# A change to a kernel

A Trainium2 kernel in Tile. Each change is traced through the code before it is run; then its result is given, and at the end why.

## The inputs

From the reference program:

~~~python
D_MODEL = 1024
BATCH = 1
SEQ = 512
DEPTH = 1
M_HEADS = 4
M_DV = 128
M_DQK = 64
M_CHUNK = 64
M_CONV = 4
A_HEADS = 8
A_DH = 64
IDX_HEADS = 8
IDX_DIM = 64
TOPK_MAX = 256
Q_BLOCK = 128
REL_BUCKETS = 32
REL_MAX_DIST = 128
D_FF = 2816
FFN_CONV = 3
EPS = 1e-6
M_WIDTH = M_HEADS * M_DV
A_WIDTH = A_HEADS * A_DH
D_MIX = M_WIDTH + A_WIDTH
IN_SIZES = (M_HEADS * M_DQK, M_HEADS * M_DQK, M_WIDTH, M_WIDTH, M_HEADS, M_HEADS,
            A_WIDTH, A_WIDTH, A_WIDTH, IDX_HEADS * IDX_DIM, IDX_DIM, IDX_HEADS)
D_IN = 2 * M_HEADS * M_DQK + 2 * M_WIDTH + 2 * M_HEADS + 3 * A_WIDTH + IDX_HEADS * IDX_DIM + IDX_DIM + IDX_HEADS
kernel_name = 'hymba_mlstm_dsa_convffn'
_first_inputs = setup_inputs
_narrow_inputs = setup_inputs
~~~

The reference program's inputs, by name, type and shape:

~~~text
x: float32 [1, 512, 1024]
norm_mix: float32 [1, 1024]
w_in: float32 [1, 1024, 3664]
mlstm_conv_w: float32 [1, 4, 512]
mlstm_conv_b: float32 [1, 512]
i_bias: float32 [1, 4]
f_bias: float32 [1, 4]
mlstm_norm: float32 [1, 512]
idx_k_norm: float32 [1, 64]
rel_bias: float32 [32, 8]
w_out: float32 [1, 1024, 1024]
norm_ffn: float32 [1, 1024]
w_up: float32 [1, 1024, 5632]
ffn_conv_w: float32 [1, 3, 5632]
ffn_conv_b: float32 [1, 5632]
w_down: float32 [1, 2816, 1024]
norm_final: float32 [1024]
~~~

## The kernel

This version passes the check below. Parts that the changes do not touch are left out, as marked.

~~~python
from collections import deque
from contextlib import ExitStack
import numpy as np
import concourse.bass as bass
import concourse.tile as tile
from concourse import mybir
from concourse._compat import with_exitstack
F32 = mybir.dt.float32
F32R = mybir.dt.float32r
BF = mybir.dt.bfloat16
AF = mybir.ActivationFunctionType
OP = mybir.AluOpType
S, D, DFF, NB = 512, 1024, 2816, 4
EPS = 1e-6
BIG = 1.0e30
MASKED = -2.0e38
TAKEN = -3.0e38
def bcast_rows(ap, n, p=128, off=0):
    return bass.AP(tensor=ap.tensor, offset=ap.offset + off, ap=[[0, p], [1, n]])
def merge(main, *sides, later=None):
    order = [((i + 0.5) / len(main), 0, i, f) for i, f in enumerate(main)]
    for n, (a, b, steps) in enumerate(sides):
        cost = [getattr(f, "cost", 1.0) for f in steps]
        at = np.cumsum(cost) - 0.5 * np.array(cost)
        order += [(a + (b - a) * at[i] / sum(cost), n + 1, i, f) for i, f in enumerate(steps)]
    for _, _, _, f in sorted(order, key=lambda z: z[:3]):
        g = later.popleft() if later else None
        f()
        if g:
            g()
@with_exitstack
def hybrid_layer(ctx: ExitStack, tc: tile.TileContext, a, out):
    nc = tc.nc
    ctx.enter_context(tc.manual_schedule())
    consts = ctx.enter_context(tc.tile_pool(name="consts", bufs=1))
    wp = ctx.enter_context(tc.tile_pool(name="weights", bufs=2))
    big = ctx.enter_context(tc.tile_pool(name="big", bufs=1))
    small = ctx.enter_context(tc.tile_pool(name="small", bufs=2))
    ps = ctx.enter_context(tc.tile_pool(name="ps", bufs=2, space=bass.MemoryType.PSUM))
    dram = ctx.enter_context(tc.tile_pool(name="dram", bufs=1, space=bass.MemoryType.DRAM))
    small.tile([128, 88], F32, name="pad", bufs=1)
    att = ExitStack()
    ap = att.enter_context(tc.tile_pool(name="att", bufs=1))
    def bank(tag):
        return ps.tile([128, 512], F32, name="bank_" + tag, tag=tag, bufs={"mm": 2, "lg": 3, "tp": 2, "av": 1}[tag])
    mm_tags = ["mm"]
    def mm_bank():
        mm_tags.append(mm_tags.pop(0))
        return bank(mm_tags[-1])
    raws, subs, nload, nsplit, first_down = [], [], [0], [0], []
    def add_raw(pieces, cuts, place=None):
        raws.append([pieces, place])
        for view, shape in cuts:
            subs.append([len(raws) - 1, view, shape, None])
    def load_to(n):
        while nload[0] < min(n, len(raws)):
            i = nload[0]
            raw = raws[i][1]
            if callable(raw):
                raws[i][1] = raw = raw()
            elif raw is None:
                raws[i][1] = raw = wp.tile([128, 2048], F32, name="raw", tag="raw", bufs=2)
            for dst, src in raws[i][0](raw):
                nc.sync.dma_start(dst, src)
            nload[0] += 1
    later = deque()
    def merged(main, *sides):
        merge(main, *sides, later=later)
        while later:
            later.popleft()()
    def split_to(n):
        while nsplit[0] < min(n, len(subs)):
            split_next()
    def split_soon(n):
        for i in range(nsplit[0], min(n, len(subs))):
            later.append(lambda i=i: split_to(i + 1))
    def split_next():
        i = nsplit[0]
# ... lines 79 to 82 left out
        hi = wp.tile([128, 1024], F32R, name="whi", tag="whi", bufs=4)
        lo = wp.tile([128, 1024], F32R, name="wlo", tag="wlo", bufs=4)
        hv = hi[:, :cnt].rearrange("p (a b) -> p a b", a=shape[0])
        lv = lo[:, :cnt].rearrange("p (a b) -> p a b", a=shape[0])
        split(hv, lv, src, nc.gpsimd if i in on_pool else None)
        subs[i][3] = (hv, lv)
        nsplit[0] += 1
        if i + 1 < len(subs) and subs[i + 1][0] != r:
            load_to(r + (5 if i + 1 >= first_down[0] else 3))
    def split(hv, lv, src, eng=None):
        nc.scalar.activation(hv, src, AF.Copy)
        (eng or nc.vector).tensor_tensor(lv, src, hv.bitcast(F32), OP.subtract)
    def cols(w, ncol, c0, width=256):
        def pieces(raw):
            dst = raw[:, :8 * width].rearrange("p (k c) -> p k c", k=8)
            src = bass.AP(tensor=w.tensor, offset=w.offset + c0, ap=[[ncol, 128], [128 * ncol, 8], [1, width]])
            return [(dst, src)]
        return pieces
    def fm_cut(j, width=256):
        return (lambda raw: raw[:, :8 * width].rearrange("p (k c) -> p k c", k=8)[:, :, j * 128:(j + 1) * 128], (8, 128))
    def tm_cut(j):
        return (lambda raw: raw.rearrange("p (k c) -> p k c", k=8)[:, 4 * j:4 * j + 4, :], (4, 256))
    def row_cut(j):
        return (lambda raw: raw[:, j * 1024:(j + 1) * 1024].rearrange("p (a b) -> p a b", a=2), (2, 512))
    def rows(w, k0):
        v = w.rearrange("o (k p) c -> (o k) p c", p=128)
        return lambda raw: [(raw.rearrange("p (k c) -> p k c", k=2), v[k0:k0 + 2].rearrange("k p c -> p k c"))]
    w_in, DIN, NF = a["w_in"], 3664, DFF // 128
    def first_pieces(raw):
        own = ((0, 2568, 256), (256, 3592, 72), (328, 1536, 8))
        def piece(c, c0, n, k0, k1):
            return raw[:, k0:k1, c:c + n], bass.AP(tensor=w_in.tensor, offset=w_in.offset + c0 + k0 * 128 * DIN,
                                                   ap=[[DIN, 128], [128 * DIN, k1 - k0], [1, n]])
        return [piece(c, c0, n, 0, 3) for c, c0, n in own] + [(x[1], x_in[1])] + [piece(0, 2568, 256, 3, 6)] + [
            piece(c, c0, n, 3, 8) for c, c0, n in own[1:]] + [piece(0, 2568, 256, 6, 8)]
    first_raw = ap.tile([128, 8, 336], F32, name="first_raw", tag="T", bufs=1)
    add_raw(first_pieces, [(lambda raw, k=k, n=n: raw[:, k:k + n, :], (n, 336)) for k, n in ((0, 3), (3, 3), (6, 2))],
            first_raw)
    for c0 in (3080, 3336):
        add_raw(cols(w_in, DIN, c0), [fm_cut(0), fm_cut(1)])
    for c0 in (1544, 1800, 2056, 2312):
        add_raw(cols(w_in, DIN, c0), [fm_cut(0), fm_cut(1)])
    add_raw(cols(w_in, DIN, 2824), [tm_cut(0), tm_cut(1)])
    for c0 in (0, 256):
        add_raw(cols(w_in, DIN, c0), [fm_cut(0), fm_cut(1)])
    for c0 in (512, 768, 1024, 1280):
        add_raw(cols(w_in, DIN, c0), [tm_cut(0), tm_cut(1)])
    for k0 in (4, 6, 0, 2):
        add_raw(rows(a["w_out"], k0), [row_cut(0), row_cut(1)])
    for c2 in range(NF // 2):
        raws.append([cols(a["w_up"], 2 * DFF, c2 * 256), None])
        raws.append([cols(a["w_up"], 2 * DFF, DFF + c2 * 256), None])
        for j in range(2):
            for r in (len(raws) - 2, len(raws) - 1):
                subs.append([r, *fm_cut(j), None])
    HF = NF // 2
    cut2 = [(k, min(2, HF - k)) for k in range(0, HF, 2)]
    tq = [dram.tile([128, 4, n, 512], F32, name=f"tq{j}") for j, (k, n) in enumerate(cut2)]
    wd = a["w_down"].rearrange("o (k p) c -> (o k) p c", p=128)
    halfbufs = []
    def half_place(i):
        def f():
            if i % 4 in (0, 2) and i < 4:
                halfbufs.append(wp.tile([128, 2048], F32, name="raw", tag="raw", bufs=2))
            return halfbufs[i % 4 // 2][:, i % 2 * 1024:(i % 2 + 1) * 1024]
        return f
    first_down.append(len(subs))
    for i, (q, f2, d2) in enumerate(((None, 0, 0), (None, 1, 0), (3, 0, 0), (0, 0, 0), (1, 0, 0), (None, 1, 1), (2, 0, 0))):
        for j, (k, n) in enumerate(cut2):
            src = (tq[j][:, q] if q is not None else
                   wd[f2 * HF + k:f2 * HF + k + n, :, d2 * 512:(d2 + 1) * 512].rearrange("k p c -> p k c"))
            view = lambda raw, n=n: raw[:, :n * 512].rearrange("p (k c) -> p k c", k=n)
# ... lines 155 to 157 left out
    def take(n=1):
        i = sub_i[0]
        sub_i[0] += n
        split_to(i + n)
        split_soon(i + n + min(look[0], 4 - n))
        return [subs[j][3] for j in range(i, i + n)]
    def mm3(ps_, lh, ll, rh, rl, first, last):
        nc.tensor.matmul(ps_, lh, rh, start=first, stop=False)
        nc.tensor.matmul(ps_, lh, rl, start=False, stop=False)
        nc.tensor.matmul(ps_, ll, rh, start=False, stop=last)
    def fm_steps(act, evac, cols_=128, tok=((0, 512),)):
        st = {}
        def open_():
            (st["w"],) = take()
            st["ps"] = mm_bank()[:cols_, :]
        def part(t0, t1, k0, k1):
            wh, wl = st["w"]
            for k in range(k0, k1):
                mm3(st["ps"][:, t0:t1], wh[:, k, :], wl[:, k, :], act[0][:, k, t0:t1], act[1][:, k, t0:t1],
                    k == 0, k == 7)
        steps = []
        for t0, t1 in tok:
            n = 2 if t1 - t0 > 256 else 4
            for k in range(0, 8, n):
                steps.append(lambda t0=t0, t1=t1, k=k, n=n: part(t0, t1, k, k + n))
# ... lines 183 to 187 left out
    def tm_steps(act, evac):
        st = {}
        steps = []
        def part(t, j):
# ... lines 192 to 197 left out
            for i in range(4):
                k = 4 * j + i
                ah, al = act[0][:, k, sl], act[1][:, k, sl]
                nc.tensor.matmul(st["ps"], ah, wh[:, i, :], start=(k == 0), stop=False)
                nc.tensor.matmul(st["ps"], al, wh[:, i, :], start=False, stop=False)
                nc.tensor.matmul(st["ps"], ah, wl[:, i, :], start=False, stop=(k == 7))
            if j == 1:
                evac(t, st["ps"])
# ... lines 206 to 210 left out
    x = [big.tile([128, D], F32, name=f"x{t}") for t in range(NB)]
    early = big.tile([128, 8 * S], F32, name="early", tag="B0")
    qv = big.tile([128, 8, S], F32, name="qv", tag="B1")
# ... lines 214 to 221 left out
    cw = consts.tile([128, 5, 4], F32)
    fw = consts.tile([128, 4, 44], F32)
    gate_b = consts.tile([128, 2, 4], F32)
    gidx = consts.tile([128, 64], F32)
    gml = big.tile([128, 512], F32, name="gml", tag="gain0")
    cds = big.tile([64, 512], F32R, name="cds", tag="gain1")
# ... lines 228 to 237 left out
    ones = consts.tile([128, 128], F32)
    nc.vector.memset(ones, 1.0)
    ident = consts.tile([128, 128], F32)
# ... lines 241 to 243 left out
    mhalf = consts.tile([128, 8], F32)
# ... lines 245 to 248 left out
    def gains(row):
        g = [big.tile([128, 512], F32, name="gain", tag=f"gain{i}") for i in range(2)]
        for i in range(2):
            nc.gpsimd.dma_start(g[i], bcast_rows(row, 512, off=i * 512))
        return g
    def rsqrt_mean(dst, ss, n):
        w = ss.shape[-1]
        nc.gpsimd.tensor_scalar(dst, ss, 1.0 / n, EPS, op0=OP.mult, op1=OP.add)
        nc.gpsimd.tensor_tensor(dst, dst, mhalf[:, :w], OP.pow)
    def to_features(src, hv, lv, t):
        for half in range(2):
            pt = bank("tp")
            for j in range(4):
                c = half * 4 + j
                nc.tensor.transpose(pt[:, j * 128:(j + 1) * 128], src[:, c * 128:(c + 1) * 128], ident)
            sl = slice(t * 128, (t + 1) * 128)
            split(hv[:, half * 4:half * 4 + 4, sl], lv[:, half * 4:half * 4 + 4, sl],
                  pt.rearrange("p (j c) -> p j c", j=4))
    hh = ap.tile([128, 8, S], F32R, name="hh", tag="A", bufs=2)
    hl = ap.tile([128, 8, S], F32R, name="hl", tag="A", bufs=2)
# ... lines 269 to 272 left out
    mq = ap.tile([128, 2, S], F32, name="mq")
    mk = ap.tile([128, 2, S], F32, name="mk")
    def norm_sq(t):
        ss = small.tile([128, 1], F32, name="ss", bufs=4)
        rs_in[t] = r = small.tile([128, 1], F32, name="r", bufs=4)
# ... lines 278 to 282 left out
        s2 = small.tile([128, 1], F32, name="ss", bufs=4)
# ... lines 284 to 288 left out
    def norm_stt(t):
        xn = xns[t] = ap.tile([128, D], F32, name="xn", tag="w5k", bufs=2)
        for hf in range(2):
            cs = slice(hf * 512, (hf + 1) * 512)
            nc.vector.scalar_tensor_tensor(xn[:, cs], x[t][:, cs], rs_in[t], pgm[hf], op0=OP.mult, op1=OP.mult)
    H = (hh, hl)
    iqS = ap.tile([128, 8, 384], F32R, name="iqS", tag="T", bufs=1)
    def to_iq(c):
        def evac(pz):
            for h, a_, b_ in ((2 * c, slice(0, 64), slice(64, 128)), (2 * c + 1, slice(64, 128), slice(0, 64))):
                nc.scalar.activation(iqS[a_, h, :], pz[a_, 128:], AF.Copy)
                nc.vector.tensor_tensor(iqS[b_, h, :], pz[a_, 128:], iqS[a_, h, :].bitcast(F32), OP.subtract)
        return evac
    misc = ap.tile([128, NB, 80], F32, name="misc")
# ... lines 303 to 338 left out
    tri_u = consts.tile([128, 128], F32)
    tri_l = consts.tile([128, 128], F32)
    identb = consts.tile([128, 128], BF)
    causal = consts.tile([128, 128], BF)
    skew = dram.tile([8, 640], F32, name="skew")
    def params_consts():
        nc.gpsimd.memset(tri_u, 0.0)
        nc.gpsimd.affine_select(out=tri_u, in_=tri_u, compare_op=OP.is_gt, fill=1.0, base=0,
                                pattern=[[-1, 128]], channel_multiplier=1)
        nc.gpsimd.memset(tri_l, 1.0)
        nc.gpsimd.affine_select(out=tri_l, in_=tri_l, compare_op=OP.is_gt, fill=0.0, base=0,
                                pattern=[[-1, 128]], channel_multiplier=1)
        nc.gpsimd.memset(causal, 0.0)
        nc.gpsimd.affine_select(out=causal, in_=causal, compare_op=OP.is_ge, fill=-BIG, base=0,
                                pattern=[[-1, 128]], channel_multiplier=1)
        nc.vector.tensor_copy(identb, ident)
    def params_bias():
        rrow = early[64:72, 0:640]
        for c0, c1 in ((0, 512), (512, 640)):
            pr = bank("tp")
            nc.tensor.matmul(pr[:8, :c1 - c0], rbs, oh[:, c0:c1], start=True, stop=True)
            nc.vector.tensor_copy(rrow[:, c0:c1], pr[:8, :c1 - c0])
        nc.gpsimd.dma_start(skew, rrow)
    bias = {}
    def params_bias2():
        bias["T"] = T = ap.tile([128, 8, 512], F32, name="T", tag="T", bufs=1)
        nc.gpsimd.dma_start(T, bass.AP(tensor=skew.tensor, offset=skew.offset, ap=[[1, 128], [640, 8], [1, 512]]))
    def backwards(v):
        (p, _), (step, n) = v.ap
        return bass.AP(tensor=v.tensor, offset=v.offset + (n - 1) * step, ap=[[p, 128], [-step, n]])
    def params_conv():
        pc = bank("tp")
        nc.tensor.transpose(pc[:, :20], crow, ident[:20, :20])
        nc.vector.tensor_copy(cw.rearrange("p a b -> p (a b)"), pc[:, :20])
        pf = bank("tp")
        for j in range(4):
            nc.tensor.transpose(pf[:, j * 44:(j + 1) * 44], frow[:, j, :], ident[:44, :44])
        nc.vector.tensor_copy(fw.rearrange("p a b -> p (a b)"), pf[:, :176])
    ikn = ap.tile([128, NB, 128], F32, name="ikn", tag="wB", bufs=3)
    ikh = ap.tile([128, S], F32R, name="ikh", tag="Q", bufs=2)
    ikl = ap.tile([128, S], F32R, name="ikl", tag="Q", bufs=2)
    iw = ap.tile([128, NB, 8], F32, name="iw")
    def misc_a():
        ssk = small.tile([128, NB], F32, name="ssk")
        for t in range(NB):
            nc.scalar.activation(ikn[:, t, :64], misc[:, t, :64], AF.Square, accum_out=ssk[:, t:t + 1])
        rk = small.tile([128, NB], F32, name="rk")
        rsqrt_mean(rk, ssk, 64)
        nc.vector.tensor_scalar(iw, misc[:, :, 64:72], float(np.float32(8 ** -0.5)), None, op0=OP.mult)
        for t in range(NB):
            for d in range(2):
                nc.vector.scalar_tensor_tensor(ikn[:, t, d * 64:(d + 1) * 64], misc[:, t, :64], rk[:, t:t + 1], gidx,
                                               op0=OP.mult, op1=OP.mult)
    def misc_b():
        pk = bank("tp")
        for t in range(NB):
            nc.tensor.transpose(pk[:, t * 128:(t + 1) * 128], ikn[:, t, :], ident)
        split(ikh, ikl, pk)
    score = {t: ap.tile([128, (t + 1) * 128], F32, name=f"score{t}") for t in range(1, NB)}
    def idx_steps():
        items = [(t, h) for h in range(8) for t in range(1, NB)]
        st = {}
        def step(i):
            if i < len(items):
# ... lines 403 to 405 left out
                q_ = iqS[:, h, (t - 1) * 128:t * 128]
                nc.tensor.matmul(st[i][:, :w], q_, ikh[:, :w], start=True, stop=False)
                nc.tensor.matmul(st[i][:, :w], q_, ikl[:, :w], start=False, stop=True)
            if 0 <= i - 1 < len(items):
                t, h = items[i - 1]
                w = (t + 1) * 128
                rl = ap.tile([128, 512], F32, name="rl", tag="wA", bufs=3)
                nc.scalar.activation(rl[:, :w], st.pop(i - 1)[:, :w], AF.Relu, scale=0.125)
                st["r", i - 1] = rl
            if i >= 2:
# ... lines 416 to 418 left out
                if h == 0:
                    nc.vector.tensor_scalar(acc[:, :w - 128], rl[:, :w - 128], iw[:, t, 0:1], None, op0=OP.mult)
                    nc.vector.scalar_tensor_tensor(acc[:, w - 128:w], rl[:, w - 128:w], iw[:, t, 0:1], causal,
                                                   op0=OP.mult, op1=OP.add)
                else:
                    nc.vector.scalar_tensor_tensor(acc[:, :w], rl[:, :w], iw[:, t, h:h + 1], acc[:, :w],
                                                   op0=OP.mult, op1=OP.add)
        return [lambda i=i: step(i) for i in range(len(items) + 2)]
    keep = {t: ap.tile([128, (t + 1) * 128], BF, name=f"keep{t}") for t in range(1, NB)}
    def top_steps(t):
        w = (t + 1) * 128
        acc = score[t][:, :w]
        m8 = {}
        def largest():
            m8[0] = small.tile([128, 8], F32, name="m8")
            nc.vector.max(m8[0], acc)
        def strike():
            nc.vector.match_replace(acc, m8[0], acc, TAKEN)
        def fin():
            nc.vector.tensor_scalar(keep[t][:, :w], acc, TAKEN, -BIG, op0=OP.not_equal, op1=OP.mult)
        return [largest, strike] * 16 + [fin]
    ig = ap.tile([128, NB, 4], F32, name="ig")
    lf = ap.tile([128, NB, 4], F32, name="lf")
    gs = ap.tile([128, NB, 4], F32, name="gs")
    rc = ap.tile([128, 4, NB, 4], F32, name="rc")
    pick = ap.tile([64, 4], F32R, name="pick")
    em = ap.tile([128, NB, 4], F32, name="em")
    G = {}
    rowsp = []
    def flat(v):
        return v.rearrange("p t h -> p (t h)")
    def gate_1():
        nc.gpsimd.tensor_scalar(cds.rearrange("p (t c) -> p t c", t=NB), ident[:64, None, :].to_broadcast([64, NB, 128]), 0.0, None,
                                op0=OP.mult)
        nc.vector.tensor_tensor(pick, ident[:64, 0:4], ident[:64, 32:36], OP.add)
        G["fp"], G["ey"], G["u1"], G["lu"], G["ru"] = (small.tile([128, NB, 4], F32, name=n)
                                                       for n in ("fp", "ey", "u1", "lu", "ru"))
        fp, ey = G["fp"], G["ey"]
        nc.vector.tensor_tensor(ig, misc[:, :, 72:76], gate_b[:, 0:1, :].to_broadcast([128, NB, 4]), OP.add)
        nc.vector.tensor_tensor(fp, misc[:, :, 76:80], gate_b[:, 1:2, :].to_broadcast([128, NB, 4]), OP.add)
        nc.vector.scalar_tensor_tensor(ey, fp, -1.0, fp, op0=OP.mult, op1=OP.min)
        nc.scalar.activation(ey, ey, AF.Exp)
    def gate_2():
        u1, ey, lu, ru = G["u1"], G["ey"], G["lu"], G["ru"]
        nc.vector.tensor_scalar(u1, ey, 1.0, None, op0=OP.add)
        nc.scalar.activation(lu, u1, AF.Ln)
        nc.vector.reciprocal(ru, u1)
        nc.vector.tensor_scalar(u1, u1, -1.0, None, op0=OP.add)
        nc.vector.tensor_tensor(ey, ey, u1, OP.subtract)
        nc.vector.tensor_tensor(ey, ey, ru, OP.mult)
    def gate_3():
        lu = G["lu"]
        nc.vector.tensor_tensor(lu, lu, G["ey"], OP.add)
        nc.vector.scalar_tensor_tensor(lf, G["fp"], 0.0, lu, op0=OP.min, op1=OP.subtract)
    def gate_4():
        pg = bank("tp")
        nc.tensor.matmul(pg[:, 0:16], tri_u, flat(lf), start=True, stop=True)
        nc.tensor.matmul(pg[:, 16:32], tri_l, flat(lf), start=True, stop=True)
        nc.tensor.matmul(pg[:, 32:48], ones, flat(lf), start=True, stop=True)
        nc.vector.tensor_copy(flat(gs), pg[:, 32:48])
        nc.vector.scalar_tensor_tensor(flat(rc[:, 0]), pg[:, 0:16], -1.0, flat(ig), op0=OP.mult, op1=OP.add)
        nc.vector.tensor_tensor(flat(rc[:, 1]), pg[:, 16:32], flat(ig), OP.add)
        nc.vector.tensor_tensor(rc[:, 2, 0:2], rc[:, 1, 0:2], gs[:, 1:3], OP.add)
        nc.vector.tensor_tensor(rc[:, 3, 0:1], rc[:, 2, 0:1], gs[:, 2:3], OP.add)
    def gate_5():
        two = ap.tile([4, 2, NB, 128], F32, name="rows2", tag="w5k", bufs=2)
        rowsp.extend([two[:, 0], two[:, 1]])
        pl = bank("tp")
        for t in range(NB):
            nc.tensor.transpose(pl[:4, t * 128:(t + 1) * 128], lf[:, t, :], ident)
        nc.scalar.activation(flat(rowsp[0]), pl[:4, :], AF.Copy)
    def gate_6():
        pb, pi = bank("tp"), bank("tp")
        for t in range(NB):
            nc.tensor.transpose(pi[:4, t * 128:(t + 1) * 128], ig[:, t, :], ident)
        for t in range(NB):
            nc.tensor.matmul(pb[:4, t * 128:(t + 1) * 128], lf[:, t, :], tri_u, start=True, stop=True)
        m, m2 = flat(rowsp[1]), flat(rowsp[0])
        nc.vector.tensor_tensor_scan(m, m2, pi[:4, :], 0.0, OP.add, OP.max)
        nc.vector.tensor_tensor(m2, pb[:4, :], m, OP.subtract)
        split(cds[0:4, :], cds[32:36, :], m2)
        G["m"] = rowsp[1]
    def gate_7():
        pm2 = bank("tp")
        for t in range(NB):
            nc.tensor.matmul(pm2[:, t * 4:(t + 1) * 4], G["m"][:, t, :], ident[:4, :4], start=True, stop=True)
        nc.scalar.activation(flat(em), pm2[:, :16], AF.Exp, scale=-1.0)
# ... lines 506 to 513 left out
    kS = big.tile([128, 8, S], F32R, name="kS", tag="B0")
    def to_aq(c):
        return lambda pz: nc.scalar.activation(aqT[:, c, :], pz, AF.Copy, scale=0.125)
    def to_ak(c):
        def evac(pz):
            k_ = ap.tile([128, S], F32, name="k_", tag="wB", bufs=3)
            nc.scalar.activation(k_, pz, AF.Copy)
            for h, a_, b_ in ((2 * c, slice(0, 64), slice(64, 128)), (2 * c + 1, slice(64, 128), slice(0, 64))):
                nc.scalar.activation(kS[a_, h, :], k_[a_, :], AF.Copy)
                (nc.gpsimd if h < 5 else nc.vector).tensor_tensor(kS[b_, h, :], k_[a_, :], kS[a_, h, :].bitcast(F32),
                                                                    OP.subtract)
        return evac
    def to_av(c2):
        return lambda t, pz: nc.scalar.activation(av[:, t, c2 * 256:(c2 + 1) * 256], pz, AF.Copy)
    ha, rsum, pout = {}, {}, {}
    qlz = ap.tile([128, 2, 2, 128], F32R, name="ql")
    def zeros():
        nc.gpsimd.tensor_scalar(qlz.rearrange("p a b c -> p (a b) c"), ident[:, None, :].to_broadcast([128, 4, 128]), 0.0,
                                None, op0=OP.mult)
    def att_steps(ts):
        items = [(t, h) for t in ts for h in range(8)]
        n = len(items)
        lg, ll, lp, qp = {}, {}, {}, {}
        def queries(j):
            t, g = divmod(j, 2)
            qd = ap.tile([128, 2, 2, 128], F32R, name="qd", tag="Q", bufs=2)
            src = aqT[:, 2 * g:2 * g + 2, t * 128:(t + 1) * 128]
            for i, a_, b_ in ((0, slice(0, 64), slice(64, 128)), (1, slice(64, 128), slice(0, 64))):
                nc.scalar.activation(qd[a_, :, i, :], src[a_], AF.Copy)
                nc.gpsimd.tensor_copy(qd[b_, :, i, :], src[a_])
            qp[j] = qd
        def second(p):
            t, c = divmod(p, 4)
            src = aqT[:, c, t * 128:(t + 1) * 128]
            for i, a_ in ((0, slice(0, 64)), (1, slice(64, 128))):
                nc.vector.tensor_tensor(qlz[a_, p % 2, i, :], src[a_], qp[p // 2][a_, c % 2, i, :].bitcast(F32), OP.subtract)
        def step(i):
            if i % 4 == 1 and i // 4 + 1 < n // 4:
                queries(i // 4 + 1)
            if i < n:
# ... lines 554 to 557 left out
                qd = qp[i // 4]
                nc.tensor.matmul(lg[i][:, :w2], qd[:, h // 2 % 2, h % 2, :], kS[:, h, :w2], start=True, stop=False)
                nc.tensor.matmul(lg[i][:, :w2], qlz[:, i // 2 % 2, h % 2, :], kS[:, h, :w2], start=False, stop=t >= 3)
                if t < 3:
                    nc.tensor.matmul(lg[i][:, :w2], identb, keep[t] if t else causal[:, None, :].to_broadcast([128, 2, 128]),
                                     start=False, stop=True)
            if 0 <= i - 3 < n:
                t, h = items[i - 3]
# ... lines 566 to 570 left out
                pT = ap.tile([128, 512], F32, name="pT", tag="wA", bufs=3)
                if t >= 3 and h % 2:
                    nc.vector.tensor_copy(pT[:, :w], pt[:, :w])
                else:
                    nc.scalar.activation(pT[:, :w], pt[:, :w], AF.Copy)
                lp[i - 3] = pT
            if 0 <= i - 1 < n:
                t, h = items[i - 1]
                w = (t + 1) * 128
                if h == 0:
                    rsum[t] = small.tile([128, 8], F32, name="rs")
                l = ap.tile([128, 512], F32, name="l", tag="wB", bufs=3)
                nm = small.tile([128, 1], F32, name="nm", bufs=4)
                nc.vector.tensor_tensor_reduce(l[:, :w], lg.pop(i - 1)[:, :w],
                                               backwards(bias["T"][:, h, :w]) if t < 3 else score[t], -1.0, 3.0e38,
                                               OP.add, OP.min, nm)
                nc.scalar.activation(l[:, :w], l[:, :w], AF.Exp, bias=nm, scale=-1.0,
# ... lines 588 to 594 left out
            if 0 <= i - 5 < n:
# ... lines 596 to 602 left out
                if h == 7:
                    rr = small.tile([128, 8], F32, name="rr")
                    nc.vector.reciprocal(rr, rsum[t])
                    ha[t] = aqT[:, :, t * 128:(t + 1) * 128]
                    nc.vector.tensor_tensor(ha[t].rearrange("p c (h d) -> p c h d", h=2),
                                            po.rearrange("p (c h d) -> p c h d", c=4, h=2),
                                            rr.rearrange("p (c h) -> p c h", c=4)[:, :, :, None].to_broadcast([128, 4, 2, 64]),
                                            OP.mult)
        def costed(i):
            def f():
                step(i)
            f.cost = items[min(i, n - 1)][0] + 2.947
            return f
        def ready():
            zeros()
            queries(0)
            second(0)
            second(1)
# ... lines 621 to 632 left out
    mv = ap.tile([128, NB, 4, 130], F32, name="mv")
    def to_conv(c):
        def evac(pz):
            y = (mq if c < 2 else mk)[:, c % 2, :]
            nc.scalar.activation(y, pz, AF.Identity, bias=cw[:, 4, c:c + 1], scale=cw[:, 3, c:c + 1])
            def tap(d):
                nc.vector.scalar_tensor_tensor(y[:, d:], pz[:, :S - d], cw[:, 3 - d, c:c + 1], y[:, d:],
                                               op0=OP.mult, op1=OP.add)
            later.extend(lambda d=d: tap(d) for d in (3, 2, 1))
        return evac
    def to_mv(c2):
        return lambda t, pz: nc.scalar.activation(mv[:, t, 2 * c2:2 * c2 + 2, :128],
                                                  pz.rearrange("p (h d) -> p h d", h=2), AF.Copy)
    past = []
    def to_mo(c2):
        return lambda t, pz: nc.vector.tensor_copy(past[0][:, t, c2 * 256:(c2 + 1) * 256], pz)
    def silus():
        nc.gpsimd.memset(mv[:, :, :, 128:130], 1.0)
        nc.scalar.activation(mq, mq, AF.Silu)
        nc.scalar.activation(mk, mk, AF.Silu)
    place = {(sb, t): (sb if t == sb else 4 + [0, 3, 5, 6][sb] + t - sb - 1) * 128
             for sb in range(NB) for t in range(sb, NB)}
    scs = {}
    den = ap.tile([128, NB, 4], F32, name="den")
    ssh = ap.tile([128, NB, 4], F32, name="ssh")
    def weight_steps():
        def decay(h):
            pcb = bank("lg")
            nc.tensor.matmul(pcb, pick[:, h:h + 1].to_broadcast([64, 128]), cds, start=True, stop=True)
            sc = (ap.tile([128, 1280], F32, name="sc", tag="w5k", bufs=2) if h < 2 else
                  past[0].rearrange("p a b -> p (a b)")[:, 2048:3328] if h == 2 else
                  qv.rearrange("p a b -> p (a b)")[:, 2048:3328])
            scs[h] = sc
# ... lines 666 to 678 left out
        def part(i):
            return ap.tile([128, S], F32R, name="part", **(dict(tag="wA", bufs=3) if i < 3 else dict(tag="wB", bufs=3) if i < 6
                                                           else dict(tag="Q", bufs=2)))
        def zeros(h):
            b_ = own[h % 2][1]
            if h == 2:
                ql["two"] = ap.tile([128, 2, S], F32R, name="mql", tag="mk")
            ql[h] = ql["two"][:, h - 2, :] if h >= 2 else ap.tile([128, S], F32R, name="mql", tag=("ql", "score3")[h])
            nc.gpsimd.tensor_scalar(ql[h][b_].rearrange("p (t c) -> p t c", t=NB),
                                    ident[b_, None, :].to_broadcast([64, NB, 128]), 0.0, None, op0=OP.mult)
        def keys(h):
            if h == 0:
                zeros(0)
                zeros(1)
            a_, b_ = own[h % 2]
            kh[h], src = part(h), mk[a_, h // 2, :]
            nc.scalar.activation(kh[h][a_], src, AF.Copy)
            nc.vector.tensor_tensor(kh[h][b_], src, kh[h][a_].bitcast(F32), OP.subtract)
            if h == 3:
                zeros(2)
                zeros(3)
        def queries(h):
            a_, b_ = own[h % 2]
            qh[h], src = part(4 + h), mq[a_, h // 2, :]
            nc.scalar.activation(qh[h][a_], src, AF.Copy)
            if h < 2:
                nc.scalar.activation(qh[h][b_], src, AF.Copy)
            else:
                nc.gpsimd.tensor_copy(qh[h][b_], src)
            nc.vector.tensor_tensor(ql[h][a_], src, qh[h][a_].bitcast(F32), OP.subtract)
        def qk(h, sb):
# ... lines 710 to 713 left out
            pq = bank("lg")
            nc.tensor.matmul(pq[:, :S - t0], kh[h][:, ks], qh[h][:, t0:], start=True, stop=False)
            nc.tensor.matmul(pq[:, :S - t0], kh[h][:, ks], ql[h][:, t0:], start=False, stop=True)
            s_ = sc[:, sb * 128:(sb + 1) * 128]
            nc.vector.scalar_tensor_tensor(s_, pq[:, o:o + 128], 0.125, s_, op0=OP.mult, op1=OP.mult)
# ... lines 719 to 730 left out
    def head_steps(pair):
# ... lines 732 to 734 left out
        def step(j):
            if j < NB:
# ... lines 737 to 739 left out
                for i, h in enumerate(hs):
                    for sb in range(t + 1):
                        o = place[sb, t]
                        nc.tensor.matmul(pn[:, i, :], scs[h][:, o:o + 128], mv[:, sb, h, :],
                                         start=(sb == 0), stop=(sb == t))
                d_ = den[:, t, cs]
                nc.vector.tensor_scalar(d_, pn[:, :, 128], -1.0, None, op0=OP.mult)
                nc.vector.tensor_tensor(d_, pn[:, :, 128], d_, OP.max)
                nc.vector.tensor_tensor(d_, d_, em[:, t, cs], OP.max)
                nc.vector.reciprocal(d_, d_)
                for i, h in enumerate(hs):
                    junk = ap.tile([128, 128], BF, name="junk", bufs=2)
                    nc.scalar.activation(junk, pn[:, i, :128], AF.Square, scale=den[:, t, h:h + 1],
                                         accum_out=ssh[:, t, h:h + 1])
                s2 = small.tile([128, 2], F32, name="s2", bufs=4)
                rsqrt_mean(s2, ssh[:, t, cs], 128)
                nc.gpsimd.tensor_tensor(s2, s2, d_, OP.mult)
                st["s", t] = s2
            if j >= 1:
                t = j - 1
                pn, s2 = st.pop(t), st.pop(("s", t))
                for i, h in enumerate(hs):
                    o_ = so[:, t, h * 128:(h + 1) * 128]
                    nc.vector.scalar_tensor_tensor(o_, pn[:, i, :128], s2[:, i:i + 1], o_, op0=OP.mult, op1=OP.mult)
        return [lambda j=j: step(j) for j in range(NB + 1)]
    past.append(big.tile([128, 8, S], F32, name="past", tag="B0"))
    so = past[0][:, 0:4, :]
    mixa = ap.tile([128, 2, 4, S], F32R, name="mixa", tag="T", bufs=1)
    def to_mix(src, mix, t):
        pt = bank("tp")
        for j in range(4):
            nc.tensor.transpose(pt[:, j * 128:(j + 1) * 128], src[:, j, :], ident)
        sl = slice(t * 128, (t + 1) * 128)
        split(mix[:, 0, :, sl], mix[:, 1, :, sl], pt.rearrange("p (j c) -> p j c", j=4))
    mm_tags[:] = ["mm", "mm", "av"]
    main = tm_steps(H, to_mv(1))
    for c2 in range(2):
        main += tm_steps(H, to_mo(c2))
    merged(main, (0.0, 0.05, decays[2:]), (0.05, 0.45, parts), (0.48, 1.0, qks),
           (0.16, 0.6, [lambda t=t: to_mix(ha[t], mixa, t) for t in range(NB)]))
    def gate_out(t):
        nc.scalar.activation(so[:, t, :], so[:, t, :], AF.Sigmoid)
        nc.gpsimd.tensor_tensor(so[:, t, :], so[:, t, :], gml, OP.mult)
    mixm = ap.tile([128, 2, 4, S], F32R, name="mixm", tag="A", bufs=2)
    def out_steps(mix, done, first, last, ahead=4):
        st = {}
        order = [(t, hf, j) for t in range(NB) for hf in range(2) for j in range(4)]
        if first:
            order[:8] = [(0, hf, j) for j in range(4) for hf in range(2)]
        if last:
            order[24:] = [(NB - 1, hf, j) for j in range(4) for hf in range(2)]
        def part(t, hf, j):
            if t == 0 and hf == 0 and j == 0:
                st["w"] = take(4)
            if j == 0:
                st[hf] = mm_bank()
            sl = slice(t * 128, (t + 1) * 128)
            wh, wl = st["w"][j]
            nc.tensor.matmul(st[hf], mix[:, 0, j, sl], wh[:, hf, :], start=(j == 0), stop=False)
            nc.tensor.matmul(st[hf], mix[:, 1, j, sl], wh[:, hf, :], start=False, stop=False)
            nc.tensor.matmul(st[hf], mix[:, 0, j, sl], wl[:, hf, :], start=False, stop=(j == 3))
            if t == NB - 1 and hf == 1 and j < ahead:
                split_to(nsplit[0] + 1)
            if j == 3:
                xs = x[t][:, hf * 512:(hf + 1) * 512]
                nc.vector.tensor_tensor(xs, st[hf], xs, OP.add)
                done(t, hf)
        return [lambda z=z: part(*z) for z in order]
    head0, head1 = head_steps(0), head_steps(1)
    main = out_steps(mixa, lambda t, hf: None, True, True)
    hm_steps = [lambda t=t: to_mix(so[:, t, :].rearrange("p (c d) -> p c d", c=4), mixm, t) for t in range(NB)]
    merged(main, (0.0, 0.355, [lambda: gate_out(0), head0[0], lambda: gate_out(1), head0[1], lambda: gate_out(2), head0[2],
                            lambda: gate_out(3), head0[3], head0[4]]),
          (0.355, 1.0, [head1[0], head1[1], head1[2], hm_steps[0], head1[3], hm_steps[1], head1[4], hm_steps[2],
                      hm_steps[3]]))
    gffn = gains(a["norm_ffn"])
    fh = big.tile([128, 8, S], F32R, name="fh", tag="B0")
    fl = big.tile([128, 8, S], F32R, name="fl", tag="B1")
    ss2 = small.tile([128, NB, 2], F32, name="ss2", bufs=1)
    def normed(t, hf):
        if hf == 0:
            xns[t] = ap.tile([128, D], F32, name="xn", tag="w5k", bufs=2)
        xn = xns[t]
        nc.scalar.activation(xn[:, hf * 512:(hf + 1) * 512], x[t][:, hf * 512:(hf + 1) * 512], AF.Square,
                             accum_out=ss2[:, t, hf:hf + 1])
        if hf == 0:
            return
        ss = small.tile([128, 1], F32, name="ss", bufs=4)
        nc.vector.tensor_tensor(ss, ss2[:, t, 0:1], ss2[:, t, 1:2], OP.add)
        r = small.tile([128, 1], F32, name="r", bufs=4)
        rsqrt_mean(r, ss, D)
        for h in range(2):
            cs = slice(h * 512, (h + 1) * 512)
            nc.vector.scalar_tensor_tensor(xn[:, cs], x[t][:, cs], r, gffn[h], op0=OP.mult, op1=OP.mult)
    def feats(t):
        to_features(xns[t], fh, fl, t)
    steps = out_steps(mixm, normed, True, True, 3)
    for i, f in enumerate(steps):
        f()
        if i in (16, 24):
            feats(i // 8 - 2)
    ffn = {}
    def conv3(y, pz, c):
        nc.scalar.activation(y, pz, AF.Identity, bias=fw[:, 3, c:c + 1], scale=fw[:, 2, c:c + 1])
        nc.vector.scalar_tensor_tensor(y[:, 2:], pz[:, :S - 2], fw[:, 0, c:c + 1], y[:, 2:], op0=OP.mult, op1=OP.add)
        nc.vector.scalar_tensor_tensor(y[:, 1:], pz[:, :S - 1], fw[:, 1, c:c + 1], y[:, 1:], op0=OP.mult, op1=OP.add)
    F = (fh, fl)
    ys = {}
    def to_gate(c):
        def evac(pz):
            ys[c] = ffn["p"].tile([128, 2, S], F32, name="yc", tag="yc", bufs=3)
            conv3(ys[c][:, 0, :], pz, c)
            nc.scalar.activation(ys[c][:, 0, :], ys[c][:, 0, :], AF.Silu)
        return evac
    def to_val(c):
        def evac(pz):
            y, g = ys.pop(c), ffn["y"]
            conv3(y[:, 1, :], pz, NF + c)
            nc.gpsimd.tensor_tensor(g[:, c, :], y[:, 0, :], y[:, 1, :], OP.mult)
            def parts():
                if c < HF:
                    split(ffn["a"][0][:, c, :], ffn["a"][1][:, c, :], g[:, c, :256])
                else:
                    nc.vector.tensor_tensor(ffn["s1"][:, c - HF, :], g[:, c - HF, 256:], g[:, c, 256:], OP.add)
            later.append(parts)
            def third():
                d = c - HF
                nc.vector.tensor_tensor(g[:, d, 256:], g[:, d, :256], g[:, d, 256:], OP.subtract)
            if c >= HF:
                later.append(third)
        return evac
    halves = ((0, 256), (256, 512))
    g0, g1 = (fm_steps(F, to_gate(c), tok=halves) for c in range(2))
    v0 = fm_steps(F, to_val(0), tok=halves)
    for f in g0[:2]:
        f()
    feats(2)
    for f in v0[:2]:
        f()
    feats(3)
    att.close()
    ffn["p"] = ctx.enter_context(tc.tile_pool(name="ffn", bufs=2))
    ffn["y"] = ffn["p"].tile([128, NF, S], F32, name="y", bufs=1)
    ffn["a"] = [ffn["p"].tile([128, HF, 256], F32R, name=n, bufs=1) for n in ("gh", "gl")]
    ffn["s1"] = ffn["p"].tile([128, HF, 256], F32, name="s1", bufs=1)
    prep = ffn["p"].tile([128, 4, 512], F32, name="prep", tag="s2", bufs=1)
    def prep_steps(k):
        def load():
            nc.gpsimd.dma_start(prep.rearrange("p (f d) c -> p f (d c)", f=2),
                                bass.AP(tensor=wd.tensor, offset=wd.offset + k * 128 * D,
                                        ap=[[D, 128], [HF * 128 * D, 2], [1, D]]))
        def comb(o, x_, y_):
            nc.vector.tensor_tensor(prep[:, o, :], prep[:, x_, :], prep[:, y_, :], OP.subtract)
        def store():
            nc.gpsimd.dma_start(tq[k // 2][:, :, k % 2, :], prep)
        def rest():
            pass
        return [load, rest, rest, rest, lambda: comb(0, 1, 0), lambda: comb(1, 3, 1), lambda: comb(3, 3, 0),
                lambda: comb(2, 2, 3), rest, store, rest, rest]
    main = g1[:2] + g0[2:] + v0[2:] + g1[2:] + fm_steps(F, to_val(1))
    for c in range(2, NF):
        main += fm_steps(F, to_gate(c)) + fm_steps(F, to_val(c))
    merged(main, (0.0, 0.99, [f for k in range(HF) for f in prep_steps(k)]))
    gfin = gains(a["norm_final"])
    pair = [[bank(tag) for tag in tags] for tags in (("lg", "lg"), ("lg", "tp"), ("tp", "av"), ("mm", "mm"))]
    y, s1 = ffn["y"], ffn["s1"]
    s2 = ffn["p"].tile([128, HF, 256], F32, name="s2", tag="s2", bufs=1)
    ops = [ffn["a"], [big.tile([128, HF, 256], F32R, name=n, tag=t) for n, t in (("bh", "B0"), ("bl", "B1"))]]
    thirds = [slice(0, 4), slice(4, 8), slice(8, HF)]
    def operand(i, src):
        return [lambda z=z: split(ops[i % 2][0][:, z, :], ops[i % 2][1][:, z, :], src[:, z, :]) for z in thirds]
    def add(b, t2, d2):
        def f(t):
            xs = x[2 * t2 + t][:, d2 * 512:(d2 + 1) * 512]
            nc.vector.tensor_tensor(xs, pair[b][t], xs, OP.add)
        return [lambda t=t: f(t) for t in range(2)]
    def second(z):
        nc.vector.tensor_tensor(s2[:, z, :], s1[:, z, :], y[:, z, :256], OP.subtract)
    def fourth(z):
        nc.vector.tensor_tensor(s2[:, z, :], y[:, HF + z.start:HF + z.stop, :256], s2[:, z, :], OP.subtract)
    def mm_down(i, c, t, w, b_, c0=0, c1=512, first=False, last=False):
        (gh, gl), (wh, wl) = ops[i % 2], w
        sl, cs = slice(t * 128, (t + 1) * 128), slice(c0, c1)
        nc.tensor.matmul(b_[:, cs], gh[:, c, sl], wh[:, cs], start=first, stop=False, skip_group_check=True)
        nc.tensor.matmul(b_[:, cs], gl[:, c, sl], wh[:, cs], start=False, stop=False, skip_group_check=True)
        nc.tensor.matmul(b_[:, cs], gh[:, c, sl], wl[:, cs], start=False, stop=last, skip_group_check=True)
    def product(i, b, fresh, chunks):
        st = {}
        def part(k, n, j, t):
            if j == 0 and t == 0:
                (st["w"],) = take()
            mm_down(i, k + j, t, [w_[:, j, :] for w_ in st["w"]], pair[b][t], first=fresh and k + j == 0, last=k + j == HF - 1)
        return [lambda k=k, n=n, j=j, t=t: part(k, n, j, t) for k, n in chunks for j in range(n) for t in range(2)]
    o_v = out.rearrange("b (t p) d -> (b t) p d", p=128)
    fin = {}
    def final(t, c0, c1, sums=None):
        if sums:
            b_, e0, e1 = sums
            nc.vector.tensor_tensor(x[t][:, e0:e1], b_, x[t][:, e0:e1], OP.add)
        if t not in fin:
            fin[t] = [ffn["p"].tile([128, D], F32, name="xn", tag="yc", bufs=3), small.tile([128, 3], F32, name="ssf"), 0, None]
        xn, ssf, i, sofar = fin[t]
        if sums and t == NB - 1:
            nc.vector.tensor_tensor_reduce(xn[:, c0:c1], x[t][:, c0:c1], x[t][:, c0:c1], 1.0, 0.0, OP.mult, OP.add,
                                           ssf[:, i:i + 1])
        else:
            nc.scalar.activation(xn[:, c0:c1], x[t][:, c0:c1], AF.Square, accum_out=ssf[:, i:i + 1])
        ms = small.tile([128, 1], F32, name="ms", bufs=4)
        if i == 0:
            nc.vector.tensor_scalar(ms, ssf[:, 0:1], 1.0 / D, EPS, op0=OP.mult, op1=OP.add)
        else:
            nc.vector.scalar_tensor_tensor(ms, ssf[:, i:i + 1], 1.0 / D, sofar, op0=OP.mult, op1=OP.add)
        fin[t][2:] = [i + 1, ms]
        if c1 - c0 == 512:
            (nc.vector if sums else nc.gpsimd).tensor_tensor(x[t][:, c0:c1], x[t][:, c0:c1], gfin[c0 // 512], OP.mult)
        elif c1 == 512:
            nc.vector.tensor_tensor(x[t][:, :512], x[t][:, :512], gfin[0], OP.mult)
    def store(t):
        xn, _, _, ms = fin[t]
        r = small.tile([128, 1], F32, name="r", bufs=4)
        nc.gpsimd.tensor_tensor(r, ms, mhalf[:, :1], OP.pow)
        nc.vector.tensor_scalar(xn[:, :512], x[t][:, :512], r, None, op0=OP.mult)
        nc.sync.dma_start(o_v[t][:, :512], xn[:, :512])
        nc.scalar.activation(xn[:, 512:], x[t][:, 512:], AF.Copy, scale=r)
        nc.scalar.dma_start(o_v[t][:, 512:], xn[:, 512:])
    a12, a22, s3 = y[:, HF:, :256], y[:, HF:, 256:], y[:, :HF, 256:]
    run = ((0, 0, True, operand(1, a12) + [lambda z=z: second(z) for z in thirds]),
           (1, 1, True, operand(2, s2) + add(0, 0, 0)),
           (2, 2, True, operand(3, s1) + add(1, 0, 0) + [lambda z=z: fourth(z) for z in thirds]),
           (3, 3, True, operand(4, s3) + add(2, 0, 1) + add(0, 0, 1)),
           (4, 2, False, operand(5, s2) + add(3, 1, 1) + add(0, 1, 1)),
           (5, 3, False, operand(6, a22) + add(2, 1, 1) + add(0, 1, 0)))
    for i, b, fresh, sides in run:
        merge(product(i, b, fresh, cut2), (0.0, 0.95, sides), later=later)
    ends = add(3, 0, 1) + [lambda: final(0, 0, 512), lambda: final(0, 512, 1024), lambda: store(0),
                           lambda: final(1, 0, 512), lambda: final(1, 512, 1024), lambda: store(1),
                           lambda: final(2, 512, 1024), lambda: final(3, 512, 1024)]
    merge(product(6, 2, False, cut2[:4]), (0.0, 1.0, ends), later=later)
    while later:
        later.popleft()()
    ws = [(k + j, [w_[:, j, :] for w_ in w]) for (k, n), w in zip(cut2[4:], take(2)) for j in range(n)]
    own = bank("lg")
    for c, w in ws:
        mm_down(6, c, 0, w, pair[2][0], last=c == HF - 1)
    final(2, 0, 512, (pair[2][0], 0, 512))
    store(2)
    for c, w in ws:
        mm_down(6, c, 1, w, pair[2][1], 0, 256, last=c == HF - 1)
    final(3, 0, 256, (pair[2][1], 0, 512))
    for c, w in ws:
        mm_down(6, c, 1, w, own, 256, 512, first=c == ws[0][0], last=c == HF - 1)
    final(3, 256, 512, (own[:, 256:], 256, 512))
    store(3)
def bucket_onehot():
    d = np.maximum(np.arange(640) - 127, 0)
    f = np.log(np.maximum(d, 1).astype(np.float32) / np.float32(16)) / np.float32(np.log(8.0)) * np.float32(16)
    large = np.minimum(16 + f.astype(np.int32), 31)
    b = np.where(d < 16, d, large)
    return (b[None, :] == np.arange(32)[:, None]).astype(np.float32)
_INS = ['x', 'norm_mix', 'w_in', 'mlstm_conv_w', 'mlstm_conv_b', 'i_bias', 'f_bias', 'mlstm_norm', 'idx_k_norm',
        'rel_bias', 'w_out', 'norm_ffn', 'w_up', 'ffn_conv_w', 'ffn_conv_b', 'w_down', 'norm_final']
def kernel(**inputs):
    import concourse.bacc as _bacc
    from concourse.bass_utils import run_bass_kernel_spmd as _run
    nc = _bacc.Bacc("TRN2", target_bir_lowering=False, num_devices=1)
    given = {n: inputs[n] for n in _INS}
    given["onehot"] = bucket_onehot()
    arrays, args = {}, {}
    for name, v in given.items():
        v = np.ascontiguousarray(v)
        arrays[f"in_{name}_dram"] = v
        args[name] = nc.dram_tensor(f"in_{name}_dram", v.shape, mybir.dt.from_np(v.dtype), kind="ExternalInput").ap()
    out = nc.dram_tensor("out_0_dram", (1, S, D), F32, kind="ExternalOutput").ap()
    with tile.TileContext(nc) as tc:
        hybrid_layer(tc, args, out)
    r = _run(nc, [arrays], core_ids=[0])
    return r.results[0]["out_0_dram"]
~~~

## The check

Each version is built for the chip and then run in the instruction-level simulator with its race detector on. The run must end, and the outputs must be finite and agree with the reference within bounds. A version can fail by a data race, a semaphore race, a deadlock, NaN or inf, wrong values, a read of memory that it has not written, or a refusal by the build. The simulator fills memory that was never written with NaN and refuses most reads of bytes that still belong to an earlier tile. Tile gives a tile its slot at its first write; tiles of one tag take their slots in the order in which the code first writes them, while other ready work may be reordered; a deadlock over slots is found when the kernel is built.

## Change 1, to the kernel above

~~~diff
--- before.py
+++ after.py
@@ -937,21 +937,21 @@
             b_, e0, e1 = sums
             nc.vector.tensor_tensor(x[t][:, e0:e1], b_, x[t][:, e0:e1], OP.add)
         if t not in fin:
-            fin[t] = [ffn["p"].tile([128, D], F32, name="xn", tag="yc", bufs=3), small.tile([128, 3], F32, name="ssf"), 0, None]
+            fin[t] = [ffn["p"].tile([128, D], F32, name="xn", tag="yc", bufs=3), small.tile([128, 3], F32, name="ssf", bufs=4), 0, None]
         xn, ssf, i, sofar = fin[t]
         if sums and t == NB - 1:
             nc.vector.tensor_tensor_reduce(xn[:, c0:c1], x[t][:, c0:c1], x[t][:, c0:c1], 1.0, 0.0, OP.mult, OP.add,
                                            ssf[:, i:i + 1])
         else:
             nc.scalar.activation(xn[:, c0:c1], x[t][:, c0:c1], AF.Square, accum_out=ssf[:, i:i + 1])
-        ms = small.tile([128, 1], F32, name="ms", bufs=4)
+        ms = small.tile([128, 1], F32, name="ms", bufs=8)
         if i == 0:
             nc.vector.tensor_scalar(ms, ssf[:, 0:1], 1.0 / D, EPS, op0=OP.mult, op1=OP.add)
         else:
             nc.vector.scalar_tensor_tensor(ms, ssf[:, i:i + 1], 1.0 / D, sofar, op0=OP.mult, op1=OP.add)
         fin[t][2:] = [i + 1, ms]
         if c1 - c0 == 512:
-            (nc.vector if sums else nc.gpsimd).tensor_tensor(x[t][:, c0:c1], x[t][:, c0:c1], gfin[c0 // 512], OP.mult)
+            nc.vector.tensor_tensor(x[t][:, c0:c1], x[t][:, c0:c1], gfin[c0 // 512], OP.mult)
         elif c1 == 512:
             nc.vector.tensor_tensor(x[t][:, :512], x[t][:, :512], gfin[0], OP.mult)
     def store(t):
@@ -968,12 +968,13 @@
            (2, 2, True, operand(3, s1) + add(1, 0, 0) + [lambda z=z: fourth(z) for z in thirds]),
            (3, 3, True, operand(4, s3) + add(2, 0, 1) + add(0, 0, 1)),
            (4, 2, False, operand(5, s2) + add(3, 1, 1) + add(0, 1, 1)),
-           (5, 3, False, operand(6, a22) + add(2, 1, 1) + add(0, 1, 0)))
+           (5, 3, False, operand(6, a22) + add(2, 1, 1) + add(0, 1, 0) +
+            [lambda: final(0, 0, 512), lambda: final(1, 0, 512), lambda: final(2, 512, 1024)]))
     for i, b, fresh, sides in run:
-        merge(product(i, b, fresh, cut2), (0.0, 0.95, sides), later=later)
-    ends = add(3, 0, 1) + [lambda: final(0, 0, 512), lambda: final(0, 512, 1024), lambda: store(0),
-                           lambda: final(1, 0, 512), lambda: final(1, 512, 1024), lambda: store(1),
-                           lambda: final(2, 512, 1024), lambda: final(3, 512, 1024)]
+        merge(product(i, b, fresh, cut2), (0.0 if i else 0.2, 0.95 if i else 1.0, sides), later=later)
+    rest = [lambda: None]
+    ends = add(3, 0, 1) + [lambda: final(0, 512, 1024)] + rest + [lambda: final(1, 512, 1024), lambda: store(0)] + rest + [
+        lambda: store(1), lambda: final(3, 512, 1024)]
     merge(product(6, 2, False, cut2[:4]), (0.0, 1.0, ends), later=later)
     while later:
         later.popleft()()
~~~

### Trace

1. The diff, in order.
 - `ssf` in pool `small`: slots 2 → 4.
 - `ms`: slots 4 → 8.
 - The 512-wide gain multiply in `final`: the `gpsimd` arm goes, always `nc.vector`.
 - Run 5 sides: three `final` calls appended, for (0, low half), (1, low half) and (2, high half).
 - Run 0: side window 0.0–0.95 becomes 0.2–1.0.
 - `ends` is rebuilt: three finals removed, no-op `rest` entries added, `store(0)` moved after `final(1, 512, 1024)`.
 - Touched: `x[0..3]`, tag `yc`, tags `ssf` and `ms`, `gfin`. No PSUM tile or shape changes.

2. `ssf`. `fin[t]` creates one per t. `ssf` of t = 0, 1, 2 are now alive together from run 5, and that of t = 3 is created in `ends`. Would two slots have blocked? t = 2 would have waited on `store(0)`, which follows it. The change gives four slots for four tiles, so no reuse happens at all.

3. `ms`. The sequence of creations is: a (t0), b (t1), c (t2) in run 5; d (t0, reads a), e (t1, reads b), f (t3) in `ends`; g (t2, reads c), h (t3, reads f), i (t3, reads h) at the tail. That is nine tiles for eight slots. The ninth needs one released tile; a's last reader is the `scalar_tensor_tensor` that makes d, long before in the Vector stream. No wait points forward.

4. Space. `ssf` grows by two slots and `ms` by four; at 32 bytes each that is 6 × 32 = 192 bytes per partition. Does it still fit? In the FFN phase `y` is 22·512·4 = 45056, `gh`/`gl` 22528, `s1` 11264, `s2` 11264, `yc` 12288: 102400. With `weights` 49152 and `big` 53248 printed, the sum is 204800, plus `consts` and `small`, against about 208 KiB = 212992. The `att` phase is of like size. The exact total is not formed here; growth is small, but this stays a residual risk.

5. Is x complete when the early finals read it? Trace `add(b, t2, d2)`, which adds `pair[b][t]` into `x[2*t2+t]`, half d2.
 - x0, x1 low: `add(0,0,0)` in run 1 and `add(1,0,0)` in run 2. Nothing later.
 - x0, x1 high: `add(2,0,1)`, `add(0,0,1)` in run 3, `add(3,0,1)` in `ends`.
 - x2, x3 high: `add(3,1,1)`, `add(0,1,1)` in run 4, `add(2,1,1)` in run 5.
 - x2, x3 low: `add(0,1,0)` in run 5, and product 6 at the tail.
 
 The finals in run 5 come after the adds in the same list, and `merge` keeps list order by increasing position. So (0, low), (1, low) and (2, high) are all complete.

6. The early finals multiply x by `gfin` in place. Does a later add touch multiplied columns? `add(3,0,1)` touches x0 and x1 columns 512:1024, still unmultiplied because `final(0, 512, 1024)` and `final(1, 512, 1024)` follow it. `final(2, 0, 512, (pair[2][0], 0, 512))` adds only into columns 0:512. No doubly treated or missed column appears.

7. The index i. For t2 the high half now runs with i = 0 in run 5, then the low half with i = 1: `sofar` is c, made with `EPS`. For t3: i = 0 in `ends`, 1 and 2 at the tail, within three columns of `ssf`. For t0 and t1: low 0, high 1. Each `store(t)` comes after the last `final` of its t: `store(0)` after both halves of t0, `store(1)` after both halves of t1.

8. Slots of `yc`, three of them. `fin[0]`, `fin[1]`, `fin[2]` take all three in run 5; the earlier `yc` tiles were finished with the last `to_val`, whose multiply into `y` precedes the run. `fin[3]` needs a fourth, first written by the Square in `final(3, 512, 1024)`. In `ends` that stands after `store(0)` and `store(1)`. The two DMAs of `store(0)`, on the sync and scalar queues, are issued before it and depend only on earlier work: `r` from Pool, the Vector multiply, the ACT copy. Is there a cycle? ACT waits for DMAs already issued, so none.

9. The Vector multiply. Operands `x[t]` and `gfin` are both F32 in SBUF starting at partition 0, so the two inputs share a quadrant; `tensor_tensor` is legal there. The read of the Square on ACT precedes the in-place write; they share `x[t]`, so Tile tracks write-after-read. `gfin` comes through `gains(a["norm_final"])`, called before `pair`, and its DMA completion is a tracked dependency. The Vector neighbours are the adds, on the same x tiles, again tracked.

10. Run 0's window. The product has 11·2 = 22 steps, sides are six: 0.2 + 0.8·0.5/6 = 0.267 up to 0.933, before the last product step at 0.977. So `operand(1, a12)` and `second` are still traced entirely before run 1 reads `ops[1]` and before `operand(2, s2)`. `ops[1]` takes `B0`/`B1` from `fh`/`fl`, whose matmuls were all traced in the FFN loop. `s2` follows `prep`, whose last store was merged in before 0.99. Later writes change nothing here.

11. PSUM. `add(2,1,1)` in run 5 reads `pair[2]` after run 4 and before run 6 resumes accumulating with `fresh` False. That was the earlier order too and depends on a mid-accumulation read; the Trainium skill's PSUM page allows a synchronised read of a partial sum in the middle of a group. The three finals touch no PSUM.

12. Python details. `rest = [lambda: None]` is a list, concatenated correctly; `merge` gives it cost 1.0. The local `rest` in `prep_steps` is separate. `final` is defined before `run`, and the lambdas carry literal arguments. `later` is drained after product 6 as before.

13. Omitted lines: `split_next` and others are partly left out, yet none names `final`'s tiles in the printed use. Weighing up: the riskiest access is the fourth `yc` tile of `fin[3]`, closed by `store(0)` standing before `final(3, 512, 1024)`; next is the in-place gain in run 5, closed by the add list of step 5. Only the space sum remains open by 192 bytes. The forecast is a pass.

Verdict before the run: it passes the check (chance of passing: 90 in 100).

### Result

The version passed the check.

## Why change 1 passed

A near version deadlocked:

~~~text
DeadlockException: Deadlock detected!
Tile ssf_5622 (needed by I-5623, InstActivation from kernel.py::946) is waiting for a slot of tag 'ssf' (without tag= or offset=, a tile's tag is its name) of pool 'small' (bufs=2); all of that tag's slots are held by ssf_5593, ssf_5610.
If the tiles on a line above must be live at the same time, raise bufs= for their tag or give some of them another tag.
  line 1014, in kernel: with tile.TileContext(nc) as tc:
~~~

From that version to this one:

~~~diff
--- before.py
+++ after.py
@@ -938,5 +938,5 @@
             nc.vector.tensor_tensor(x[t][:, e0:e1], b_, x[t][:, e0:e1], OP.add)
         if t not in fin:
-            fin[t] = [ffn["p"].tile([128, D], F32, name="xn", tag="yc", bufs=3), small.tile([128, 3], F32, name="ssf"), 0, None]
+            fin[t] = [ffn["p"].tile([128, D], F32, name="xn", tag="yc", bufs=3), small.tile([128, 3], F32, name="ssf", bufs=4), 0, None]
         xn, ssf, i, sofar = fin[t]
         if sums and t == NB - 1:
@@ -945,5 +945,5 @@
         else:
             nc.scalar.activation(xn[:, c0:c1], x[t][:, c0:c1], AF.Square, accum_out=ssf[:, i:i + 1])
-        ms = small.tile([128, 1], F32, name="ms", bufs=4)
+        ms = small.tile([128, 1], F32, name="ms", bufs=8)
         if i == 0:
             nc.vector.tensor_scalar(ms, ssf[:, 0:1], 1.0 / D, EPS, op0=OP.mult, op1=OP.add)
~~~

The change could most easily have broken on slots of `small`. The pool is opened with `bufs=2`, and `final` creates one `ssf` per t. The three calls added to run 5, `final(0, 0, 512)`, `final(1, 0, 512)` and `final(2, 512, 1024)`, first-write three `ssf` tiles before any later half has run. An `ssf` stays held until its t's last `final` has written its column and `ms` has read it; those calls come later, in `ends` and the tail. The third tile therefore waits for calls that stand behind it in program order.

The near version lacks `bufs=4` on `ssf` and `bufs=8` on `ms`. Its message shows the first of these: a third `ssf`, needed by an InstActivation, waits while two others hold all slots of `bufs=2`. The rule comes from the message: tiles live together under one tag need that many slots. With `bufs=4`, four tiles get four slots.

`ms` with `bufs=8` faces nine creations, the ninth after the first has been read. Whether four `ms` slots would also have failed is not run. The fourth `yc` tile, of `fin[3]`, follows `store(0)`, which frees the slot of `fin[0]`.

On a chip. No chip run of this version is shown, and a pass in the simulator leaves that open.

The trace in hindsight. The forecast was right. Step 2 decided it: four `ssf` slots for four tiles. Its sentence "t = 2 would have waited on `store(0)`, which follows it" names the wrong holder: `ssf` is last read by the `ms` instruction of `final(0, 512, 1024)`, not by `store(0)`, which reads only `xn`, `x`, `ms`, `mhalf` and its own `r`. The deadlock itself is rightly foreseen.

Step 8 says all three `yc` slots are taken and the fourth follows `store(0)`; this recounts correctly. Step 3's nine `ms` tiles recount correctly. Step 10's 0.267, 0.933 and 0.977 recount correctly. Step 4 left a space doubt; the pass settles it for the build.

To carry over. When calls that open a per-tile statistic are moved ahead of the calls that finish it, count how many tiles of each tag are then live together, including tags that inherit the pool's `bufs`, against the slots.
